# A change to a kernel

A Trainium2 kernel in Tile for eight cores. Each change is traced through the code before it is run; then its result is given, and at the end why.

## The inputs

From the reference program:

~~~python
D_MODEL = 2048
BATCH = 1
SEQ = 256
DEPTH = 2
HEAD_DIM = 128
FOX_HEADS = 8
DSA_HEADS = 8
IDX_HEADS = 16
IDX_DIM = 64
IDX_TOPK_MAX = 256
SWA_HEADS = 32
SWA_KV_HEADS = 4
SWA_HEAD_DIM = 64
SWA_WINDOW = 128
Q_BLOCK = 128
DSA_Q_BLOCK = 64
ROPE_THETA = 10000.0
EPS = 1e-6
NEG = -1e30
FOX_W = FOX_HEADS * HEAD_DIM
DSA_W = DSA_HEADS * HEAD_DIM
SWA_W = SWA_HEADS * SWA_HEAD_DIM
SWA_KV_W = SWA_KV_HEADS * SWA_HEAD_DIM
EVEN_SPLITS = [FOX_W, FOX_W, FOX_W, FOX_W, FOX_HEADS,
               DSA_W, DSA_W, DSA_W, DSA_W,
               IDX_HEADS * IDX_DIM, IDX_DIM, IDX_HEADS]
EVEN_IN = sum(EVEN_SPLITS)
ODD_SPLITS = [SWA_W, SWA_KV_W, SWA_KV_W, SWA_W]
ODD_IN = sum(ODD_SPLITS)
N_EVEN = (DEPTH + 1) // 2
N_ODD = DEPTH // 2
kernel_name = "hybrid_fox_dsa_swa_gated"
_drawn_inputs = setup_float32
def setup_float32(seed: int = 0) -> dict:
    key = jax.random.key(0)
    ks = jax.random.split(key, 13)
    nrm = lambda k, shape, s: jax.random.normal(k, shape, jnp.float32) * s
    gain = lambda k, shape: 1.0 + 0.02 * jax.random.normal(k, shape, jnp.float32)
    return {
        "x": nrm(ks[0], (BATCH, SEQ, D_MODEL), 1.0),
        "norm_even": gain(ks[1], (N_EVEN, D_MODEL)),
        "w_in_even": nrm(ks[2], (N_EVEN, D_MODEL, EVEN_IN), D_MODEL ** -0.5),
        "b_f_even": nrm(ks[3], (N_EVEN, FOX_HEADS), 0.1),
        "g_qk_fox": gain(ks[4], (N_EVEN, 2, HEAD_DIM)),
        "g_qk_dsa": gain(ks[5], (N_EVEN, 2, HEAD_DIM)),
        "g_kidx": gain(ks[6], (N_EVEN, IDX_DIM)),
        "w_out_even": nrm(ks[7], (N_EVEN, FOX_W + DSA_W, D_MODEL), (FOX_W + DSA_W) ** -0.5),
        "norm_odd": gain(ks[8], (N_ODD, D_MODEL)),
        "w_in_odd": nrm(ks[9], (N_ODD, D_MODEL, ODD_IN), D_MODEL ** -0.5),
        "g_qk_swa": gain(ks[10], (N_ODD, 2, SWA_HEAD_DIM)),
        "sinks": nrm(ks[11], (N_ODD, SWA_HEADS), 0.5),
        "w_out_odd": nrm(ks[12], (N_ODD, SWA_W, D_MODEL), SWA_W ** -0.5),
    }
def setup_float32(seed=0):
    import zlib
    import numpy as np
    out = dict(_drawn_inputs(seed))
    spreads = {}
    factors = {'norm_even': 3.835,
     'b_f_even': 4.288,
     'g_qk_fox': 8.0,
     'g_qk_dsa': 8.0,
     'g_kidx': 6.165,
     'norm_odd': 8.0,
     'g_qk_swa': 8.0,
     'sinks': 33.726}
    for name, (base, spread) in spreads.items():
        noise = np.random.default_rng([zlib.crc32(name.encode()), seed]).standard_normal(out[name].shape)
        drawn = base * np.exp(spread * noise) if base else spread * noise
        out[name] = __import__('jax').numpy.asarray(drawn.astype(out[name].dtype))
    for name, factor in factors.items():
        out[name] = (out[name] * factor).astype(out[name].dtype)
    return out
def setup_inputs():
    return {k: jnp.asarray(v).astype(jnp.bfloat16) for k, v in setup_float32(0).items()}
~~~

## The kernel

This version passes the check below. Parts that the changes do not touch are left out, as marked.

~~~python
import numpy as np
import ml_dtypes
import concourse.bass as bass
from concourse import mybir
F32 = mybir.dt.float32
F32R = mybir.dt.float32r
BF = mybir.dt.bfloat16
F16 = mybir.dt.float16
ALU = mybir.AluOpType
ACT = mybir.ActivationFunctionType
AX = mybir.AxisListType
EPS = 1e-6
NEG = -1e30
# ... lines 14 to 22 left out
    triu = (i[:, None] <= i[None, :]).astype(np.float32)
# ... lines 24 to 32 left out
    c128, s128 = tab(128)
    shared = np.concatenate([ident, triu, sel, c64.reshape(128, 128), s64.reshape(128, 128)], 1)
    per, perb = [], []
    causal = np.where(i[None, :] <= i[:, None], 0.0, NEG).astype(np.float32)
# ... lines 37 to 41 left out
        own = np.zeros((128, 256), np.float32)
# ... lines 43 to 54 left out
def kernel(tc, ins, outs):
    nc = tc.nc
    V, S, G, T = nc.vector, nc.scalar, nc.gpsimd, nc.tensor
    shared_np, per_np, perb_np, ident_np = _consts()
    d_shared = nc.inline_tensor(shared_np, name="cst_shared")
    d_per = nc.inline_tensor(per_np, name="cst_per")
# ... lines 61 to 64 left out
    def bulk(out, in_, depth=3):
        d = nc.sync.dma_start(out=out, in_=in_)
        if len(hist) >= depth:
            tc.add_manual_dep(
                d.ins, hist[-depth].ins.name,
                mybir.DependencyInfo(mybir.DependencyClass.Sync, mybir.DependencyReason.DATA),
                reason="dma pacing")
        hist.append(d)
        return d
    from contextlib import ExitStack
    with ExitStack() as es:
        cp = es.enter_context(tc.sbuf_pool(name="cp", bufs=1))
        wk = es.enter_context(tc.sbuf_pool(name="wk", bufs=2))
        ps = es.enter_context(tc.psum_pool(name="ps", bufs=2))
        def acc(shape=(128, 512), dt=F32):
            return ps.tile(list(shape), dt, name="acc", tag="acc", bufs=4)
        def tp(shape, dt):
# ... lines 82 to 87 stand in the diff
        gx = cp.tile([16, 128], BF, name="gx")
        ld(out=gx[:], in_=ins["norm_even"][0].rearrange("(a b) -> a b", b=128))
        x = [cp.tile([128, 2, 512], BF, name=f"x{c}", tag=f"shA{c}") for c in range(4)]
        xin = ins["x"][0].rearrange("(t p) d -> p t d", p=128)
        pid = nc.sync.partition_id()
        W1 = ins["w_in_even"][0].rearrange("(kt p) n -> p kt n", p=128)
        W2 = ins["w_in_odd"][0].rearrange("(kt p) n -> p kt n", p=128)
# ... lines 95 to 97 left out
        def load_wi(c):
            sl = slice(c * 4, (c + 1) * 4)
# ... lines 100 to 108 left out
        cper = cp.tile([128, 900], F32, name="cper")
        ld(out=cper[:, 0:132], in_=d_per[bass.ds(pid, 1), :, 0:132].rearrange("a p f -> p (a f)"))
        cs = cp.tile([128, 544], F32, name="cs")
        ld(out=cs[:], in_=d_shared[:, :])
        gki = cp.tile([128, 64], BF, name="gki")
        ld(out=gki[:], in_=ins["g_kidx"][0:1, :].partition_broadcast(128))
# ... lines 115 to 130 stand in the diff
            for e in range(2):
                bulk(wv[c][:, e * 4:e * 4 + 4, 0:256], W1[:, c * 8 + e * 4:c * 8 + e * 4 + 4, bass.ds(hoff + 2048, 256)])
            ld(out=wv[c][:, :, 256:258], in_=W1[:, sl, bass.ds((pid % 4) * 2 + 4096, 2)])
        bfb = cp.tile([128, 2], BF, name="bfb")
        ld(out=bfb[:], in_=ins["b_f_even"][0:1, bass.ds((pid % 4) * 2, 2)].partition_broadcast(128))
        cpb = cp.tile([128, 384], BF, name="cpb")
        ld(out=cpb[:], in_=d_perb[bass.ds(pid, 1), :, :].rearrange("a p f -> p (a f)"))
        wg = [cp.tile([128, 4, 256], BF, name=f"wg{c}", tag=f"shD{c}") for c in range(4)]
        for c in range(4):
            bulk(wg[c][:], W1[:, c * 4:(c + 1) * 4, bass.ds(hoff + 3072, 256)])
        gsw = cp.tile([128, 128], BF, name="gsw")
        ld(out=gsw[:], in_=ins["g_qk_swa"].rearrange("a b c -> a (b c)")[0:1, :].partition_broadcast(128))
        snk = cp.tile([128, 4], BF, name="snk")
        ld(out=snk[:], in_=ins["sinks"][0:1, bass.ds(pid * 4, 4)].partition_broadcast(128))
        xo = cp.tile([128, 2, 256], BF, name="xo")
        bulk(xo[:], xin[:, :, bass.ds(pid * 256, 256)])
# ... lines 147 to 158 stand in the diff
        woo = [cp.tile([128, 4, 256], BF, name=f"woo{c}", tag=f"shD{c}") for c in range(4)]
        for c in range(4):
            bulk(woo[c][:], ins["w_out_odd"][0].rearrange("(kt p) n -> p kt n", p=128)[:, c * 4:(c + 1) * 4, :])
        rq = cp.tile([128, 3, 8, 16], F32, name="rq")
        rk = cp.tile([128, 8, 32], F32, name="rk")
        mrecv = cp.tile([128, 2, 256], BF, name="mrecv")
        yall = [cp.tile([128, 8, 2, 128], F16, name=f"yall{t}") for t in range(2)]
        xall = [cp.tile([128, 8, 256], F16, name=f"xall{t}") for t in range(2)]
# ... lines 167 to 173 left out
        def bcast(dst, src, **kw):
            s = next(sems)
            n = cc.remote_dma_broadcast_einops(dst, src, remote_sem=s, **kw)
            cc.wait_inc(s, n, acquire=[dst])
        S.preload_act_table_set("natural_log_exp_and_others")
        identF = cs[:, 0:128]
        triu = cs[:, 128:256]
        selc = cs[:, 256:288]
# ... lines 182 to 184 left out
        f_negc, f_dsa, f_fox = cper[:, 128:129], cper[:, 129:130], cper[:, 130:131]
        c128 = cper[:, 132:388].rearrange("p (t d) -> p t d", t=2)
        s128 = cper[:, 388:644].rearrange("p (t d) -> p t d", t=2)
        mown = cper[0:32, 644:900]
        win0, causal, fI = cpb[:, 0:128], cpb[:, 128:256], cpb[:, 256:384]
        pid_v = V.partition_id()
# ... lines 191 to 193 left out
        ones = cp.tile([128, 128], F32, name="ones")
# ... lines 195 to 197 left out
        identH = cp.tile([128, 128], F16, name="identH")
        G.tensor_copy(out=identH[:], in_=identB[:])
        gxp = sp([128, 16], BF)
        T.transpose(gxp[:], gx[:], identB[0:16, 0:16])
        gxT = cp.tile([128, 16], F32, name="gxT")
        V.tensor_copy(out=gxT[:], in_=gxp[:])
        xh = cp.tile([128, 16, 256], F16, name="xh")
        xl = cp.tile([128, 16, 128], F16, name="xl", tag="shF")
        xr = [cp.tile([128, 4, 256], F32R, name=f"xr{c}", tag=f"shE{c}") for c in range(4)]
        ssx = cp.tile([128, 2, 4], F32, name="ssx")
        own = bass.ds((pid_v % 2) * 128, 128)
        xps = []
        for c in range(4):
            xp = acc((128, 4, 256), BF)
            xps.append(xp)
# ... lines 213 to 235 stand in the diff
            T.matmul(u[:], lhsT=xh[:, kt, ownt], rhs=wi[kt // 4][:, kt % 4, :], start=(kt == 0), stop=False)
            T.matmul(u[:], lhsT=xl[:, kt, :], rhs=wi[kt // 4][:, kt % 4, :], start=False, stop=(kt == 15))
        msx = cp.tile([128, 2], F32, name="msx")
        V.tensor_reduce(out=msx[:], in_=ssx[:], axis=AX.X, op=ALU.add)
        V.tensor_scalar(out=msx[:], in0=msx[:], scalar1=1.0 / 2048, scalar2=EPS, op0=ALU.mult, op1=ALU.add)
        epsx = cp.tile([128, 2], F32, name="epsx")
# ... lines 242 to 254 stand in the diff
        S.activation(out=rik[:], in_=rik[:], func=ACT.Ln, scale=1.0 / 64, bias=epso[:])
        S.activation(out=rik[:], in_=rik[:], func=ACT.Exp, scale=-0.5)
        z = cp.tile([128, 388], F32, name="z")
        t2 = wk.tile([128, 4, 2, 32], F32, name="t2", bufs=1)
        uq = u[:, 0:256].rearrange("p (h f d) -> p h f d", h=4, f=2)
        V.tensor_tensor(out=z[:, 0:256].rearrange("p (h d) -> p h d", h=4), in0=u[:, 0:256].rearrange("p (h d) -> p h d", h=4),
# ... lines 261 to 263 left out
        V.tensor_copy(out=z[:, 384:388], in_=u[:, bass.ds((pid_v // 2) * 4 + 320, 4)])
        V.tensor_tensor(out=z[:, 0:256], in0=z[:, 0:256], in1=t2[:].rearrange("p a b d -> p (a b d)"), op=ALU.add)
        t3 = wk.tile([128, 2, 64], F32, name="t3", bufs=1)
        V.scalar_tensor_tensor(out=t3[:, 0], in0=u[:, 256:320], scalar=rik[:], in1=gc[:, 0], op0=ALU.mult, op1=ALU.mult)
        V.scalar_tensor_tensor(out=t3[:, 1, 0:32], in0=u[:, 288:320], scalar=rik[:], in1=gc[:, 1, 0:32], op0=ALU.mult, op1=ALU.mult)
        V.scalar_tensor_tensor(out=t3[:, 1, 32:64], in0=u[:, 256:288], scalar=rik[:], in1=gc[:, 1, 32:64], op0=ALU.mult, op1=ALU.mult)
        V.tensor_tensor(out=z[:, 256:384].rearrange("p (a d) -> p a d", a=2),
                        in0=t3[:, 0].unsqueeze(1).to_broadcast([128, 2, 64]),
                        in1=t3[:, 1].unsqueeze(1).to_broadcast([128, 2, 64]), op=ALU.add)
        payk = cp.tile([128, 32], F32, name="payk")
        def idx_exchange():
            zp = sp([128, 4, 128])
            T.transpose(zp[:, 0], z[:, 0:128], identF)
            T.transpose(zp[:, 1], z[:, 128:256], identF)
            T.transpose(zp[0:4, 3], z[:, 384:388], identF)
# ... lines 279 to 413 stand in the diff
            G.tensor_copy(out=gw2[:, :, f], in_=g5[:, :, 1 - f])
        A2 = cp.tile([128, 2, 5, 64], F32, name="A2", tag="shE0")
        B2 = cp.tile([128, 2, 5, 64], F32, name="B2", tag="shE1")
        for t in range(2):
            for q, hs in ((0, slice(0, 4)), (1, slice(4, 5))):
                n = hs.stop - hs.start
                for dst, gg, tab in ((A2, gsw[:, 64 * q:64 * q + 64], c64[:, t]),
# ... lines 421 to 499 stand in the diff
            for m in range(2):
                T.matmul(op[:, m], lhsT=xo[:, t, m * 128:(m + 1) * 128], rhs=identB[:], start=True, stop=False)
                for kt in range(16):
                    T.matmul(op[:, m], lhsT=woe[kt // 4][:, kt % 4, m * 128:(m + 1) * 128], rhs=yall[t][:, kt // 2, kt % 2, :],
                             start=False, stop=(kt == 15))
            xpay = cp.tile([128, 2, 128], F16, name=f"xpay{t}")
# ... lines 506 to 509 left out
            qp = sp([128, 1])
# ... lines 511 to 516 left out
            S.copy(out=xh1[:], in_=op[:])
            x1h[t] = xh1
        qkT2 = [cp.tile([128, 3, 128], F16, name=f"qkT2{t}") for t in range(2)]
        v2 = [cp.tile([128, 64], F16, name=f"v2{t}") for t in range(2)]
        st2 = {}
# ... lines 522 to 528 stand in the diff
            V.tensor_scalar(out=ms[:], in0=ms[:], scalar1=1.0 / 2048, scalar2=EPS, op0=ALU.mult, op1=ALU.add)
            eps2 = wk.tile([128, 1], F32, name="eps2")
            V.tensor_scalar(out=eps2[:], in0=ms[:], scalar1=EPS, scalar2=None, op0=ALU.mult)
            rs2 = wk.tile([128, 1], F32, name="rs2")
            S.activation(out=rs2[:], in_=ms[:], func=ACT.Ln)
            S.activation(out=rs2[:], in_=rs2[:], func=ACT.Exp, scale=-0.5)
            dg = wk.tile([128, 128], F32, name="dg")
            V.tensor_scalar(out=dg[:], in0=identF, scalar1=rs2[:], scalar2=None, op0=ALU.mult)
            u5 = up[:, 0:320].rearrange("p (h f d) -> p h f d", h=5, f=2)
            ta = wk.tile([128, 320], F32, name="ta2")
            tb = wk.tile([128, 5, 2, 32], F32, name="tb2")
            sq = wk.tile([128, 320], F32, name="sq2")
# ... lines 541 to 551 left out
            V.tensor_tensor(out=ta[:, 256:320], in0=ta[:, 256:320], in1=tbf[:, 256:320], op=ALU.add)
            V.tensor_scalar(out=zz[:, 256:384].rearrange("p (a d) -> p a d", a=2), in0=ta[:, 256:320].unsqueeze(1).to_broadcast([128, 2, 64]),
                            scalar1=r5[:, 4:5], scalar2=None, op0=ALU.mult)
            V.tensor_scalar(out=r5[:], in0=r5[:], scalar1=0.125, scalar2=None, op0=ALU.mult)
            S.activation(out=v2[t][:], in_=up[:, 320:384], func=ACT.Copy, scale=rs2[:])
# ... lines 557 to 562 stand in the diff
                    T.matmul(gp[:, m], lhsT=wg2[kt // 4][:, kt % 4, m * 128:(m + 1) * 128],
                             rhs=xall[t][:, kt // 2, (kt % 2) * 128:(kt % 2) * 128 + 128], start=(kt == 0), stop=(kt == 15))
# ... lines 565 to 582 stand in the diff
            n = 128 * (t + 1)
            zp = tp([128, 3, 128], F16)
            for m in (2, 0, 1):
                T.transpose(zp[:, m], d["zz"][:, m * 128:(m + 1) * 128], identH[:])
            V.tensor_copy(out=qkT2[t][:], in_=zp[:])
            S2 = [sp([128, 2, n]) for j in range(2)]
            for j in range(2):
                for m in range(2):
                    for kt in range(t + 1):
                        o = S2[j][:, m, kt * 128:(kt + 1) * 128]
                        T.matmul(o, lhsT=identB[:], rhs=causal if kt == t else win0, start=True, stop=False)
                        T.matmul(o, lhsT=qkT2[t][64 * j:64 * j + 64, m, :],
                                 rhs=qkT2[kt][64 * j:64 * j + 64, 2, :], start=False, stop=True)
            d["S"] = S2
        def soft2(t):
# ... lines 598 to 601 left out
            mx = wk.tile([128, 4], F32, name="mx2")
            den = wk.tile([128, 4], F32, name="den2")
            esk = wk.tile([128, 4], F32, name="esk")
            mv = mx[:].rearrange("p (m j) -> p j m", j=2)
            for j in range(2):
                V.tensor_reduce(out=mv[:, j], in_=d["S"][j][:], axis=AX.X, op=ALU.max)
# ... lines 608 to 610 left out
                for m in range(2):
                    hh = 2 * m + j
                    S.activation(out=P2[:, hh, 0:n], in_=d["S"][j][:, m], func=ACT.Exp, scale=r5[:, hh:hh + 1], bias=mx[:, hh:hh + 1],
                                 accum_out=den[:, hh:hh + 1])
# ... lines 615 to 621 left out
        def pv2(t):
            d = st2[t]
            PTp = tp([128, 4, 2, 128], F16)
            for hh in range(4):
                for kt in range(t + 1):
                    T.transpose(PTp[:, hh, kt], d["P"][:, hh, kt * 128:(kt + 1) * 128], identH[:])
            PT = wk.tile([128, 4, 2, 128], F16, name="PT2", tag="wr", bufs=4)
            S.copy(out=PT[:, 0:2, 0:t + 1], in_=PTp[:, 0:2, 0:t + 1])
            V.tensor_copy(out=PT[:, 2:4, 0:t + 1], in_=PTp[:, 2:4, 0:t + 1])
            Op = acc([128, 2, 128])
            for hh in range(4):
                m, j = hh // 2, hh % 2
                for kt in range(t + 1):
                    T.matmul(Op[64 * j:64 * j + 64, m], lhsT=v2[kt][:], rhs=PT[:, hh, kt], start=(kt == 0), stop=(kt == t))
            y2p = cp.tile([128, 2, 128], F16, name=f"y2p{t}")
            V.tensor_tensor(out=y2p[:], in0=Op[:], in1=d["gt"][:], op=ALU.mult)
            bcast(y2all[t][:], y2p[:], repeat="R p h q -> S p R h q")
        out = outs[0][0]
        def final(t):
            fp = acc((128, 256))
            for m in range(2):
                T.matmul(fp[:, m * 128:(m + 1) * 128], lhsT=x1h[t][:, m], rhs=identH[:], start=(m == 0), stop=False)
            for kt in range(16):
                T.matmul(fp[:], lhsT=y2all[t][:, kt // 2, kt % 2, :], rhs=woo[kt // 4][:, kt % 4, :], start=False, stop=(kt == 15))
            opay = cp.tile([128, 256], BF, name=f"opay{t}")
# ... lines 647 to 667 stand in the diff
~~~

## The check

Each version is built for the chip and then run in the instruction-level simulator with its race detector on. The run must end, and the outputs must be finite and agree with the reference within bounds. A version can fail by a data race, a semaphore race, a deadlock, NaN or inf, wrong values, a read of memory that it has not written, or a refusal by the build. The simulator fills memory that was never written with NaN and refuses most reads of bytes that still belong to an earlier tile. Tile gives a tile its slot at its first write; tiles of one tag take their slots in the order in which the code first writes them, while other ready work may be reordered; a deadlock over slots is found when the kernel is built. The race detector takes semaphore waits and drains, with what follows from them, as order. Queue order serves between TensorE's matmuls and transposes, except in the row-tile case below; on another engine it does not order a compute instruction's write after an earlier compute instruction's read, whatever the distance. It also counts as data races, when nothing orders them, two engines on one PSUM bank and 32-partition quadrant, reads included; two matmuls from different row tiles of one tiling mode into one bank and quadrant; and two Pool instructions in which different Q7 cores both read or both write the same 16 partitions, the cores being counted from each operand's start partition. A wait on an engine's compute instruction covers its earlier compute instructions. Most reads of SBUF or PSUM bytes last written under another tensor's name are refused, padding included.

## Change 1, to the kernel above

~~~diff
--- before.py
+++ after.py
@@ -82,6 +82,8 @@
             return ps.tile(list(shape), dt, name="tp", tag="tp", bufs=2)
         def sp(shape, dt=F32):
             return ps.tile(list(shape), dt, name="sps", tag="s", bufs=2)
+        E_ = mybir.EngineType
+        es.enter_context(tc.manual_schedule(engines={E_.PE, E_.DVE, E_.Activation, E_.Pool, E_.SP}))
         ld = nc.sync.dma_start
         identB = cp.tile([128, 128], BF, name="identB")
         ld(out=identB[:], in_=d_ident[:, :])
@@ -115,16 +117,20 @@
         go = cp.tile([2, 128], BF, name="go")
         ld(out=go[:], in_=ins["norm_odd"][0:1, bass.ds(pid * 256, 256)].rearrange("a (m p) -> (a m) p", p=128))
         hoff = (pid // 4) * 4104 + (pid % 4) * 256
-        wqk = [cp.tile([128, 2, 512], BF, name=f"wqk{c}", tag=f"shC{c}") for c in range(8)]
-        gqf = cp.tile([128, 256], BF, name="gqf")
-        gqd = cp.tile([128, 256], BF, name="gqd")
-        for c in range(8):
+        wqk4 = [cp.tile([128, 2, 2, 512], BF, name=f"wqk{c}", tag=f"shG{c}") for c in range(4)]
+        wqk = [wqk4[c // 2][:, c % 2] for c in range(8)]
+        for c in range(5):
+            q4, k0, k1 = ((0, 0, 2), (0, 2, 4), (1, 0, 4), (2, 0, 4), (3, 0, 4))[c]
             for j in range(2):
-                bulk(wqk[c][:, :, j * 256:(j + 1) * 256],
-                     W1[:, c * 2:(c + 1) * 2, bass.ds(hoff + j * 1024, 256)])
-        ld(out=cper[:, 132:900], in_=d_per[bass.ds(pid, 1), :, 132:900].rearrange("a p f -> p (a f)"))
-        ld(out=gqf[:], in_=ins["g_qk_fox"].rearrange("a b c -> a (b c)")[0:1, :].partition_broadcast(128))
-        ld(out=gqd[:], in_=ins["g_qk_dsa"].rearrange("a b c -> a (b c)")[0:1, :].partition_broadcast(128))
+                bulk(wqk4[q4][:].rearrange("p a b c -> p (a b) c")[:, k0:k1, j * 256:(j + 1) * 256],
+                     W1[:, q4 * 4 + k0:q4 * 4 + k1, bass.ds(hoff + j * 1024, 256)])
+            if c == 2:
+                ld(out=cper[:, 132:900], in_=d_per[bass.ds(pid, 1), :, 132:900].rearrange("a p f -> p (a f)"))
+            if c == 3:
+                gqf = cp.tile([128, 256], BF, name="gqf")
+                ld(out=gqf[:], in_=ins["g_qk_fox"].rearrange("a b c -> a (b c)")[0:1, :].partition_broadcast(128))
+                gqd = cp.tile([128, 256], BF, name="gqd")
+                ld(out=gqd[:], in_=ins["g_qk_dsa"].rearrange("a b c -> a (b c)")[0:1, :].partition_broadcast(128))
         wv = [cp.tile([128, 8, 258], BF, name=f"wv{c}") for c in range(2)]
         for c in range(2):
             sl = slice(c * 8, (c + 1) * 8)
@@ -147,12 +153,12 @@
         woe = [cp.tile([128, 4, 256], BF, name=f"woe{c}", tag=f"shA{c}") for c in range(4)]
         for c in range(4):
             bulk(woe[c][:], ins["w_out_even"][0].rearrange("(kt p) n -> p kt n", p=128)[:, c * 4:(c + 1) * 4, :])
-        w2 = [cp.tile([128, 2, 384], BF, name=f"w2{c}", tag=f"shC{c}") for c in range(8)]
-        for c in range(8):
-            sl = slice(c * 2, (c + 1) * 2)
+        w2 = [cp.tile([128, 4, 384], BF, name=f"w2{c}", tag=f"shG{c}") for c in range(4)]
+        for c in range(4):
+            sl = slice(c * 4, (c + 1) * 4)
             bulk(w2[c][:, :, 0:256], W2[:, sl, bass.ds(pid * 256, 256)])
-            bulk(w2[c][:, :, 256:320], W2[:, sl, bass.ds((pid // 2) * 64 + 2048, 64)])
-            bulk(w2[c][:, :, 320:384], W2[:, sl, bass.ds((pid // 2) * 64 + 2304, 64)])
+            for j in range(2):
+                bulk(w2[c][:, :, 256 + 64 * j:320 + 64 * j], W2[:, sl, bass.ds((pid // 2) * 64 + 2048 + 256 * j, 64)])
         wg2 = [cp.tile([128, 4, 256], BF, name=f"wg2{c}", tag=f"shB{c}") for c in range(4)]
         for c in range(4):
             bulk(wg2[c][:], W2[:, c * 4:(c + 1) * 4, bass.ds(pid * 256 + 2560, 256)])
@@ -213,23 +219,39 @@
             for j in range(4):
                 for t in range(2):
                     T.transpose(xp[:, j, t * 128:(t + 1) * 128], x[c][:, t, j * 128:(j + 1) * 128], identB[:])
-        for c in range(4):
-            xp = xps[c]
+        def ssq(c):
+            jk2 = wk.tile([128, 512], BF, name="jk2", bufs=1)
+            V.tensor_tensor_reduce(out=jk2[:], in0=x[c][:, 1, :], in1=x[c][:, 1, :], scale=1.0, scalar=0.0,
+                                   op0=ALU.mult, op1=ALU.add, accum_out=ssx[:, 1, c:c + 1])
+        def xevac(c):
             for j in range(4):
                 kt = c * 4 + j
-                S.activation(out=xr[c][:, j, :], in_=xp[:, j, :], func=ACT.Identity, scale=gxT[:, kt:kt + 1])
+                if c == 3 and j >= 2:
+                    V.tensor_scalar(out=xr[c][:, j, :], in0=xps[c][:, j, :], scalar1=gxT[:, kt:kt + 1], scalar2=None, op0=ALU.mult)
+                else:
+                    S.activation(out=xr[c][:, j, :], in_=xps[c][:, j, :], func=ACT.Identity, scale=gxT[:, kt:kt + 1])
                 if j % 2 == 1:
                     G.tensor_copy(out=xh[:, kt - 1:kt + 1, :], in_=xr[c][:, j - 1:j + 1, :])
+        def xlow(c):
             for j in range(4):
                 kt = c * 4 + j
-                V.scalar_tensor_tensor(out=xl[:, kt, :], in0=xp[:, j, own], scalar=gxT[:, kt:kt + 1],
+                V.scalar_tensor_tensor(out=xl[:, kt, :], in0=xps[c][:, j, own], scalar=gxT[:, kt:kt + 1],
                                        in1=xh[:, kt, own], op0=ALU.mult, op1=ALU.subtract)
+        ssq(0)
+        ssq(1)
+        xevac(0)
+        xevac(1)
+        xlow(0)
+        ssq(2)
+        xevac(2)
+        xlow(1)
+        xevac(3)
+        xlow(2)
+        xlow(3)
+        ssq(3)
         for c in range(4):
             jk = wk.tile([128, 512], BF, name="jk", bufs=1)
             S.activation(out=jk[:], in_=x[c][:, 0, :], func=ACT.Square, accum_out=ssx[:, 0, c:c + 1])
-            jk2 = wk.tile([128, 512], BF, name="jk2", bufs=1)
-            V.tensor_tensor_reduce(out=jk2[:], in0=x[c][:, 1, :], in1=x[c][:, 1, :], scale=1.0, scalar=0.0,
-                                   op0=ALU.mult, op1=ALU.add, accum_out=ssx[:, 1, c:c + 1])
         ownt = bass.ds((pid_t % 2) * 128, 128)
         u = sp([128, 336])
         for kt in range(16):
@@ -242,13 +264,13 @@
         V.tensor_scalar(out=epsx[:], in0=msx[:], scalar1=EPS, scalar2=None, op0=ALU.mult)
         epso = cp.tile([128, 1], F32, name="epso")
         V.tensor_copy(out=epso[:], in_=epsx[:, bass.ds(pid_v % 2, 1)])
-        rsx = cp.tile([128, 2], F32, name="rsx")
-        S.activation(out=rsx[:], in_=msx[:], func=ACT.Ln)
-        S.activation(out=rsx[:], in_=rsx[:], func=ACT.Exp, scale=-0.5)
         gc = cp.tile([128, 2, 64], F32, name="gc")
         V.tensor_tensor(out=gc[:, 0], in0=gki[:], in1=co64, op=ALU.mult)
         V.tensor_tensor(out=gc[:, 1, 0:32], in0=gki[:, 32:64], in1=so64[:, 0:32], op=ALU.mult)
         V.tensor_tensor(out=gc[:, 1, 32:64], in0=gki[:, 0:32], in1=so64[:, 32:64], op=ALU.mult)
+        rsx = cp.tile([128, 2], F32, name="rsx")
+        S.activation(out=rsx[:], in_=msx[:], func=ACT.Ln)
+        S.activation(out=rsx[:], in_=rsx[:], func=ACT.Exp, scale=-0.5)
         rik = cp.tile([128, 1], F32, name="rik")
         jk3 = cp.tile([128, 64], F32, name="jk3")
         S.activation(out=jk3[:], in_=u[:, 256:320], func=ACT.Square, accum_out=rik[:])
@@ -279,135 +301,236 @@
             T.transpose(zp[:, 2], z[:, 256:384], identF)
             S.copy(out=pay[:, 0:2], in_=zp[:, 0:2])
             V.tensor_copy(out=pay[0:4, 2], in_=zp[0:4, 3])
+            V.tensor_copy(out=payk[:], in_=zp[:, 2, bass.ds((pid_v // 2) * 32, 32)])
             bcast(rq[:], pay[:], rearrange="R p t (S i) -> S p t R i", sizes={"i": 16})
-            V.tensor_copy(out=payk[:], in_=zp[:, 2, bass.ds((pid_v // 2) * 32, 32)])
             bcast(rk[:], payk[:], repeat="R p f -> S p R f")
+        qk_ps = [acc() for t in range(2)]
+        wrs = {}
+        def conv(c):
+            wr = wrs[c] = wk.tile([128, 2, 512], F32R, name="wr", bufs=4)
+            if c in (0, 1, 2):
+                G.tensor_copy(out=wr[:], in_=wqk[c])
+            elif c in (5, 7):
+                V.tensor_copy(out=wr[:], in_=wqk[c])
+            else:
+                S.copy(out=wr[:], in_=wqk[c])
+        def qkmm(c):
+            for k in range(2):
+                kt = c * 2 + k
+                for t in range(2):
+                    T.matmul(qk_ps[t][:], lhsT=xr[kt // 4][:, kt % 4, t * 128:(t + 1) * 128], rhs=wrs[c][:, k, :],
+                             start=(kt == 0), stop=(kt == 15))
+        gsel = cp.tile([128, 256], F32, name="gsel")
+        gsl2 = cp.tile([128, 2, 2, 64], F32, name="gsl2")
+        A1 = cp.tile([128, 2, 2, 128], F32, name="A1")
+        B1 = cp.tile([128, 2, 2, 128], F32, name="B1")
+        def tables1():
+            V.tensor_scalar(out=gsl2[:].rearrange("p a b d -> p (a b d)"), in0=gqd[:], scalar1=f_dsa, scalar2=None, op0=ALU.mult)
+            V.scalar_tensor_tensor(out=gsel[:], in0=gqf[:], scalar=f_fox, in1=gsl2[:].rearrange("p a b d -> p (a b d)"),
+                                   op0=ALU.mult, op1=ALU.add)
+            gs4 = gsel[:].rearrange("p (q f d) -> p q f d", q=2, f=2)
+            for f in range(2):
+                V.tensor_copy(out=gsl2[:, :, f], in_=gs4[:, :, 1 - f])
+            for t in range(2):
+                V.tensor_tensor(out=A1[:, t], in0=gsel[:].rearrange("p (q d) -> p q d", q=2),
+                                in1=c128[:, t].unsqueeze(1).to_broadcast([128, 2, 128]), op=ALU.mult)
+                V.tensor_tensor(out=B1[:, t], in0=gsl2[:].rearrange("p q f d -> p q (f d)"),
+                                in1=s128[:, t].unsqueeze(1).to_broadcast([128, 2, 128]), op=ALU.mult)
+        conv(0)
+        qkmm(0)
+        conv(1)
+        qkmm(1)
+        conv(2)
+        conv(3)
+        idx_exchange()
+        qkmm(2)
+        qkmm(3)
+        conv(4)
+        conv(5)
+        qkmm(4)
+        conv(7)
+        qkmm(5)
+        conv(6)
+        tables1()
+        dgs = []
+        for t in range(2):
+            dg = wk.tile([128, 128], F32, name="dg")
+            V.tensor_scalar(out=dg[:], in0=identF, scalar1=rsx[:, t:t + 1], scalar2=None, op0=ALU.mult)
+            dgs.append(dg)
         iws = cp.tile([128, 4], F32, name="iws")
         dsel = cp.tile([128, 4, 32], F32, name="dsel")
         rl = cp.tile([128, 2, 2, 256], F32, name="rl", tag="shF")
-        def idx_logits():
-            iwp = tp([128, 4], F32)
-            T.matmul(iwp[:], lhsT=rq[0:4, 2].rearrange("p a b -> p (a b)"), rhs=identF[0:4, 0:4], start=True, stop=True)
-            V.tensor_copy(out=iws[:], in_=iwp[:])
-            V.tensor_tensor(out=dsel[:], in0=selc.unsqueeze(1).to_broadcast([128, 4, 32]),
-                            in1=iws[:].unsqueeze(2).to_broadcast([128, 4, 32]), op=ALU.mult)
-            for j in range(2):
-                lp = sp([128, 2, 256])
-                for pr in range(2):
-                    for t in range(2):
-                        T.matmul(lp[:, pr, t * 128:(t + 1) * 128], lhsT=rq[64 * j:64 * j + 64, pr].rearrange("p a b -> p (a b)"),
-                                 rhs=rk[64 * j:64 * j + 64, :, :].rearrange("p (b t) i -> p t b i", t=2)[:, t], start=True, stop=True)
-                if j == 0:
-                    S.activation(out=rl[:, j], in_=lp[:], func=ACT.Relu)
-                else:
-                    V.tensor_scalar(out=rl[:, j], in0=lp[:], scalar1=0.0, scalar2=None, op0=ALU.max)
+        iwp = tp([128, 4], F32)
+        T.matmul(iwp[:], lhsT=rq[0:4, 2].rearrange("p a b -> p (a b)"), rhs=identF[0:4, 0:4], start=True, stop=True)
+        gop = tp([128, 2], BF)
+        T.transpose(gop[:], go[:], identB[0:2, 0:2])
+        lps = []
+        for j in range(2):
+            lp = sp([128, 2, 256])
+            lps.append(lp)
+            for pr in range(2):
+                for t in range(2):
+                    T.matmul(lp[:, pr, t * 128:(t + 1) * 128], lhsT=rq[64 * j:64 * j + 64, pr].rearrange("p a b -> p (a b)"),
+                             rhs=rk[64 * j:64 * j + 64, :, :].rearrange("p (b t) i -> p t b i", t=2)[:, t], start=True, stop=True)
+        V.tensor_copy(out=iws[:], in_=iwp[:])
+        V.tensor_tensor(out=dsel[:], in0=selc.unsqueeze(1).to_broadcast([128, 4, 32]),
+                        in1=iws[:].unsqueeze(2).to_broadcast([128, 4, 32]), op=ALU.mult)
+        goT = cp.tile([128, 2], F32, name="goT")
+        V.tensor_copy(out=goT[:], in_=gop[:])
+        S.activation(out=rl[:, 0], in_=lps[0][:], func=ACT.Relu)
+        V.tensor_scalar(out=rl[:, 1], in0=lps[1][:], scalar1=0.0, scalar2=None, op0=ALU.max)
+        qkmm(6)
+        qkmm(7)
         sc = cp.tile([32, 256], F32, name="sc")
-        def idx_score():
-            scp = sp([32, 256])
-            for n in range(4):
-                j, pr = n // 2, n % 2
-                T.matmul(scp[:], lhsT=dsel[:, 2 * pr + j], rhs=rl[:, j, pr], start=(n == 0), stop=(n == 3))
-            V.tensor_tensor(out=sc[:], in0=scp[:], in1=mown, op=ALU.add)
-        qk_ps = [acc() for t in range(2)]
-        for c in range(8):
-            wr = wk.tile([128, 2, 512], F32R, name="wr", bufs=4)
-            if c in (0, 2):
-                G.tensor_copy(out=wr[:], in_=wqk[c][:])
-            elif c in (5, 7):
-                V.tensor_copy(out=wr[:], in_=wqk[c][:])
-            else:
-                S.copy(out=wr[:], in_=wqk[c][:])
-            for k in range(2):
-                kt = c * 2 + k
-                for t in range(2):
-                    T.matmul(qk_ps[t][:], lhsT=xr[kt // 4][:, kt % 4, t * 128:(t + 1) * 128], rhs=wr[:, k, :],
-                             start=(kt == 0), stop=(kt == 15))
-            if c == 2:
-                idx_exchange()
-            if c == 5:
-                idx_logits()
-        idx_score()
-        gsel = cp.tile([128, 256], F32, name="gsel")
-        gsl2 = cp.tile([128, 2, 2, 64], F32, name="gsl2")
-        G.tensor_scalar(out=gsl2[:].rearrange("p a b d -> p (a b d)"), in0=gqd[:], scalar1=f_dsa, scalar2=None, op0=ALU.mult)
-        G.tensor_scalar(out=gsel[:], in0=gqf[:], scalar1=f_fox, scalar2=None, op0=ALU.mult)
-        G.tensor_tensor(out=gsel[:], in0=gsel[:], in1=gsl2[:].rearrange("p a b d -> p (a b d)"), op=ALU.add)
-        gs4 = gsel[:].rearrange("p (q f d) -> p q f d", q=2, f=2)
-        for f in range(2):
-            G.tensor_copy(out=gsl2[:, :, f], in_=gs4[:, :, 1 - f])
-        A1 = cp.tile([128, 2, 2, 128], F32, name="A1")
-        B1 = cp.tile([128, 2, 2, 128], F32, name="B1")
+        scp = sp([32, 256])
+        for n in range(4):
+            j, pr = n // 2, n % 2
+            T.matmul(scp[:], lhsT=dsel[:, 2 * pr + j], rhs=rl[:, j, pr], start=(n == 0), stop=(n == 3))
+        V.tensor_tensor(out=sc[:], in0=scp[:], in1=mown, op=ALU.add)
+        rsB = cp.tile([128, 256], F32, name="rsB")
+        rbp = sp([128, 256])
         for t in range(2):
-            G.tensor_tensor(out=A1[:, t], in0=gsel[:].rearrange("p (q d) -> p q d", q=2),
-                            in1=c128[:, t].unsqueeze(1).to_broadcast([128, 2, 128]), op=ALU.mult)
-            G.tensor_tensor(out=B1[:, t], in0=gsl2[:].rearrange("p q f d -> p q (f d)"),
-                            in1=s128[:, t].unsqueeze(1).to_broadcast([128, 2, 128]), op=ALU.mult)
+            T.matmul(rbp[:, t * 128:(t + 1) * 128], lhsT=ones[:], rhs=dgs[t][:], start=True, stop=True)
         qkT = [cp.tile([128, 4, 128], F32R, name=f"qkT{t}") for t in range(2)]
-        tas = {}
-        def qk_post(t, E):
+        uns, tas = {}, {}
+        def qk_norm(t):
             uu = qk_ps[t]
-            u4 = uu[:].rearrange("p (h f d) -> p h f d", h=4, f=2)
-            sq = wk.tile([128, 512], F32, name="sq")
-            S.activation(out=sq[:], in_=uu[:], func=ACT.Square)
-            ta = tas[t] = wk.tile([128, 4, 128], F32, name="ta")
-            tb = wk.tile([128, 4, 2, 64], F32, name="tb")
-            for q in range(2):
-                E.tensor_tensor(out=ta[:, 2 * q:2 * q + 2], in0=uu[:, 256 * q:256 * q + 256].rearrange("p (h d) -> p h d", h=2),
-                                in1=A1[:, t, q].unsqueeze(1).to_broadcast([128, 2, 128]), op=ALU.mult)
-                yield
-            for q in range(2):
-                for f in range(2):
-                    E.tensor_tensor(out=tb[:, 2 * q:2 * q + 2, f], in0=u4[:, 2 * q:2 * q + 2, 1 - f],
-                                    in1=B1[:, t, q, 64 * f:64 * f + 64].unsqueeze(1).to_broadcast([128, 2, 64]), op=ALU.mult)
-                yield
-            E.tensor_tensor(out=ta[:], in0=ta[:], in1=tb[:].rearrange("p h f d -> p h (f d)"), op=ALU.add)
-            yield
             r4 = wk.tile([128, 4], F32, name="r4")
-            V.tensor_reduce(out=r4[:], in_=sq[:].rearrange("p (h d) -> p h d", h=4), axis=AX.X, op=ALU.add)
+            sq = wk.tile([128, 128], F32, name="sq")
+            for h in range(4):
+                S.activation(out=sq[:], in_=uu[:, h * 128:(h + 1) * 128], func=ACT.Square, accum_out=r4[:, h:h + 1])
             S.activation(out=r4[:], in_=r4[:], func=ACT.Ln, scale=1.0 / 128, bias=epsx[:, t:t + 1])
             S.activation(out=r4[:], in_=r4[:], func=ACT.Exp, scale=-0.5)
+            un = uns[t] = wk.tile([128, 4, 128], F32, name="un")
             for h in range(4):
-                S.activation(out=ta[:, h], in_=ta[:, h], func=ACT.Copy, scale=r4[:, h:h + 1])
-            yield
+                S.activation(out=un[:, h], in_=uu[:, h * 128:(h + 1) * 128], func=ACT.Copy, scale=r4[:, h:h + 1])
+        def qk_rope(t, E):
+            un = uns[t]
+            u4 = un[:].rearrange("p h (f d) -> p h f d", f=2)
+            ta = tas[t] = wk.tile([128, 4, 128], F32, name="ta")
+            tb = wk.tile([128, 4, 2, 64], F32, name="tb", bufs=1)
+            for q in range(2):
+                hs = slice(2 * q, 2 * q + 2)
+                E.tensor_tensor(out=ta[:, hs], in0=un[:, hs], in1=A1[:, t, q].unsqueeze(1).to_broadcast([128, 2, 128]), op=ALU.mult)
+                for f in range(2):
+                    E.tensor_tensor(out=tb[:, hs, f], in0=u4[:, hs, 1 - f],
+                                    in1=B1[:, t, q, 64 * f:64 * f + 64].unsqueeze(1).to_broadcast([128, 2, 64]), op=ALU.mult)
+                E.tensor_tensor(out=ta[:, hs], in0=ta[:, hs], in1=tb[:, hs].rearrange("p h f d -> p h (f d)"), op=ALU.add)
         def qk_tr(t):
             qp = tp([128, 4, 128], F32)
             for h in range(4):
                 T.transpose(qp[:, h], tas[t][:, h], identF)
-            V.tensor_copy(out=qkT[t][:], in_=qp[:])
+            S.copy(out=qkT[t][:], in_=qp[:])
+        vs = [cp.tile([128, 256], F16, name=f"vs{t}") for t in range(2)]
         lf = cp.tile([128, 2, 2], F32, name="lf")
-        ab = cp.tile([128, 2, 2], F32, name="ab")
         afs = cp.tile([128, 2, 2], F32, name="afs")
-        def forget():
-            V.tensor_scalar(out=ab[:], in0=afs[:], scalar1=-1.0, scalar2=None, op0=ALU.mult)
-            V.tensor_tensor(out=ab[:], in0=ab[:], in1=afs[:], op=ALU.max)
-            S.activation(out=ab[:], in_=ab[:], func=ACT.Exp, scale=-1.0)
-            S.activation(out=ab[:], in_=ab[:], func=ACT.Ln, bias=1.0)
-            yield
-            V.scalar_tensor_tensor(out=lf[:], in0=afs[:], scalar=0.0, in1=ab[:], op0=ALU.min, op1=ALU.subtract)
-            V.tensor_scalar(out=lf[:], in0=lf[:], scalar1=f_negc, scalar2=None, op0=ALU.mult)
-            yield
-        def run(g):
-            for _ in g:
-                pass
-        vs = [cp.tile([128, 256], F16, name=f"vs{t}") for t in range(2)]
-        for t in range(2):
+        def vproj(t):
             vp = acc((128, 258))
             for kt in range(16):
                 T.matmul(vp[:], lhsT=xh[:, kt, t * 128:(t + 1) * 128], rhs=wv[kt // 8][:, kt % 8, :], start=(kt == 0), stop=(kt == 15))
             S.activation(out=vs[t][:], in_=vp[:, 0:256], func=ACT.Copy, scale=rsx[:, t:t + 1])
-            V.scalar_tensor_tensor(out=afs[:, t, :], in0=vp[:, 256:258], scalar=rsx[:, t:t + 1], in1=bfb[:], op0=ALU.mult, op1=ALU.add)
-        import itertools
-        side = itertools.chain(qk_post(0, V), qk_post(1, V), forget())
+            S.activation(out=afs[:, t], in_=vp[:, 256:258], func=ACT.Copy, scale=rsx[:, t:t + 1])
+        def forget(t):
+            ab = wk.tile([128, 2], F32, name="ab")
+            G.tensor_tensor(out=afs[:, t], in0=afs[:, t], in1=bfb[:], op=ALU.add)
+            S.activation(out=ab[:], in_=afs[:, t], func=ACT.Abs)
+            S.activation(out=ab[:], in_=ab[:], func=ACT.Exp, scale=-1.0)
+            S.activation(out=ab[:], in_=ab[:], func=ACT.Ln, bias=1.0)
+            G.tensor_scalar(out=lf[:, t], in0=afs[:, t], scalar1=0.0, scalar2=None, op0=ALU.min)
+            G.tensor_tensor(out=lf[:, t], in0=lf[:, t], in1=ab[:], op=ALU.subtract)
+            G.tensor_scalar(out=lf[:, t], in0=lf[:, t], scalar1=f_negc, scalar2=None, op0=ALU.mult)
+        gate = cp.tile([128, 2, 2, 128], F32, name="gate", tag="shE2")
+        gps = {}
+        def gproj(t, h):
+            if t not in gps:
+                gps[t] = acc((128, 2, 128))
+            for kt in range(16):
+                T.matmul(gps[t][:, h], lhsT=wg[kt // 4][:, kt % 4, h * 128:(h + 1) * 128], rhs=xh[:, kt, t * 128:(t + 1) * 128],
+                         start=(kt == 0), stop=(kt == 15))
+        def silu(dst, src, rows):
+            V.tensor_tensor(out=dst, in0=src, in1=rows.unsqueeze(1).to_broadcast([128, 2, 128]), op=ALU.mult)
+            ge = wk.tile([128, 2, 128], F32, name="ge")
+            G.tensor_scalar(out=ge[:], in0=dst, scalar1=-40.0, scalar2=None, op0=ALU.max)
+            S.activation(out=ge[:], in_=ge[:], func=ACT.Exp, scale=-1.0)
+            S.activation(out=ge[:], in_=ge[:], func=ACT.Ln, bias=1.0)
+            S.activation(out=ge[:], in_=ge[:], func=ACT.Exp, scale=-1.0)
+            G.tensor_tensor(out=dst, in0=dst, in1=ge[:], op=ALU.mult)
+        Sps = {}
+        def scores1(t):
+            n = 128 * (t + 1)
+            s_ = Sps[t] = acc((128, 2, n))
+            for kt in range(t + 1):
+                for h in range(2):
+                    o = s_[:, h, kt * 128:(kt + 1) * 128]
+                    l0 = lf[:, 0, h:h + 1].to_broadcast([128, 128])
+                    T.matmul(o, lhsT=qkT[t][:, h], rhs=qkT[kt][:, 2 + h], start=True, stop=False)
+                    if kt == t:
+                        T.matmul(o, lhsT=identB[:], rhs=causal, start=False, stop=False)
+                    if kt == 0:
+                        T.matmul(o, lhsT=l0, rhs=triu, start=False, stop=False)
+                    else:
+                        T.matmul(o, lhsT=l0, rhs=ones[:], start=False, stop=False)
+                        T.matmul(o, lhsT=lf[:, 1, h:h + 1].to_broadcast([128, 128]), rhs=triu, start=False, stop=False)
+                    T.matmul(o, lhsT=fI, rhs=mrecv[:, t, kt * 128:(kt + 1) * 128], start=False, stop=True)
+        Pts = {}
+        def softmax1(t):
+            n = 128 * (t + 1)
+            Pt = Pts[t] = wk.tile([128, 2, 256], F16, name="Pt")
+            mx = wk.tile([128, 2], F32, name="mx")
+            den = wk.tile([128, 2], F32, name="den")
+            V.tensor_reduce(out=mx[:], in_=Sps[t][:], axis=AX.X, op=ALU.max)
+            V.tensor_scalar(out=mx[:], in0=mx[:], scalar1=-(128.0 ** -0.5), scalar2=None, op0=ALU.mult)
+            for h in range(2):
+                S.activation(out=Pt[:, h, 0:n], in_=Sps[t][:, h], func=ACT.Exp, scale=128.0 ** -0.5, bias=mx[:, h:h + 1], accum_out=den[:, h:h + 1])
+            V.reciprocal(out=den[:], in_=den[:])
+            for h in range(2):
+                V.tensor_scalar(out=Pt[:, h, 0:n], in0=Pt[:, h, 0:n], scalar1=den[:, h:h + 1], scalar2=None, op0=ALU.mult)
+        def ptr1(t):
+            PTp = tp([128, 2, 2, 128], F16)
+            for h in range(2):
+                for kt in range(t + 1):
+                    T.transpose(PTp[:, h, kt], Pts[t][:, h, kt * 128:(kt + 1) * 128], identH[:])
+            PT = Pts[t, "T"] = wk.tile([128, 2, 2, 128], F16, name="PT")
+            V.tensor_copy(out=PT[:, :, 0:t + 1], in_=PTp[:, :, 0:t + 1])
+        def pv1(t):
+            PT = Pts[t, "T"]
+            Op = sp([128, 2, 128])
+            for h in range(2):
+                for kt in range(t + 1):
+                    T.matmul(Op[:, h], lhsT=vs[kt][:, h * 128:(h + 1) * 128], rhs=PT[:, h, kt], start=(kt == 0), stop=(kt == t))
+            ypay = cp.tile([128, 2, 128], F16, name=f"ypay{t}")
+            V.tensor_tensor(out=ypay[:], in0=Op[:], in1=gate[:, t], op=ALU.mult)
+            bcast(yall[t][:], ypay[:], repeat="R p h q -> S p R h q")
+        qk_norm(0)
+        S.copy(out=rsB[:], in_=rbp[:])
+        qk_rope(0, G)
+        vproj(0)
+        qk_norm(1)
+        gproj(0, 0)
+        gproj(0, 1)
         for r in range(8):
             m8 = wk.tile([32, 8], F32, name="m8")
             V.max(out=m8[:], in_=sc[:])
-            next(side, None)
             V.match_replace(out=sc[:], in_to_replace=m8[:], in_values=sc[:], imm_value=-3.0e38)
-            next(side, None)
         mk = cp.tile([32, 256], BF, name="mk")
         V.tensor_scalar(out=mk[:], in0=sc[:], scalar1=-2.0e38, scalar2=NEG, op0=ALU.is_gt, op1=ALU.mult)
+        forget(0)
         bcast(mrecv[:], mk[:], repeat="R (t i) k -> S (R i) t k", sizes={"t": 2})
-        run(side)
+        qk_tr(0)
+        silu(gate[:, 0], gps[0][:], rsB[:, 0:128])
+        qk_rope(1, V)
+        scores1(0)
+        softmax1(0)
+        vproj(1)
+        forget(1)
+        ptr1(0)
+        gproj(1, 0)
+        pv1(0)
+        qk_tr(1)
+        gproj(1, 1)
+        scores1(1)
+        softmax1(1)
+        silu(gate[:, 1], gps[1][:], rsB[:, 128:256])
         gw2 = cp.tile([128, 2, 2, 32], F32, name="gw2")
         g5 = gsw[:].rearrange("p (q f d) -> p q f d", q=2, f=2)
         for f in range(2):
@@ -421,79 +544,13 @@
                                      (B2, gw2[:, q].rearrange("p f d -> p (f d)"), s64[:, t])):
                     G.tensor_tensor(out=dst[:, t, hs], in0=gg.unsqueeze(1).to_broadcast([128, n, 64]),
                                     in1=tab.unsqueeze(1).to_broadcast([128, n, 64]), op=ALU.mult)
+            if t == 0:
+                ptr1(1)
+                pv1(1)
         nsink = cp.tile([128, 4], F32, name="nsink")
         G.tensor_scalar(out=nsink[:], in0=snk[:], scalar1=-1.0, scalar2=None, op0=ALU.mult)
         sinkF = cp.tile([128, 4], F32, name="sinkF")
         G.tensor_copy(out=sinkF[:], in_=snk[:])
-        rsB = cp.tile([128, 256], F32, name="rsB")
-        rbp = sp([128, 256])
-        for t in range(2):
-            dg = wk.tile([128, 128], F32, name="dg")
-            V.tensor_scalar(out=dg[:], in0=identF, scalar1=rsx[:, t:t + 1], scalar2=None, op0=ALU.mult)
-            T.matmul(rbp[:, t * 128:(t + 1) * 128], lhsT=ones[:], rhs=dg[:], start=True, stop=True)
-        S.copy(out=rsB[:], in_=rbp[:])
-        gop = tp([128, 2], BF)
-        T.transpose(gop[:], go[:], identB[0:2, 0:2])
-        goT = cp.tile([128, 2], F32, name="goT")
-        V.tensor_copy(out=goT[:], in_=gop[:])
-        gp = acc((128, 2, 256))
-        def gproj(h):
-            for kt in range(16):
-                T.matmul(gp[:, h], lhsT=wg[kt // 4][:, kt % 4, h * 128:(h + 1) * 128], rhs=xh[:, kt, :], start=(kt == 0), stop=(kt == 15))
-        gproj(0)
-        qk_tr(0)
-        gproj(1)
-        qk_tr(1)
-        Sp = []
-        for t in range(2):
-            n = 128 * (t + 1)
-            s_ = acc((128, 2, n))
-            Sp.append(s_)
-            for h in range(2):
-                for kt in range(t + 1):
-                    o = s_[:, h, kt * 128:(kt + 1) * 128]
-                    l0 = lf[:, 0, h:h + 1].to_broadcast([128, 128])
-                    if kt == 0:
-                        T.matmul(o, lhsT=l0, rhs=triu, start=True, stop=False)
-                    else:
-                        T.matmul(o, lhsT=l0, rhs=ones[:], start=True, stop=False)
-                        T.matmul(o, lhsT=lf[:, 1, h:h + 1].to_broadcast([128, 128]), rhs=triu, start=False, stop=False)
-                    if kt == t:
-                        T.matmul(o, lhsT=identB[:], rhs=causal, start=False, stop=False)
-                    T.matmul(o, lhsT=qkT[t][:, h], rhs=qkT[kt][:, 2 + h], start=False, stop=False)
-                    T.matmul(o, lhsT=fI, rhs=mrecv[:, t, kt * 128:(kt + 1) * 128], start=False, stop=True)
-        gate = cp.tile([128, 2, 256], F32, name="gate", tag="shE2")
-        ge = cp.tile([128, 2, 256], F32, name="ge", tag="shE3")
-        V.tensor_tensor(out=gate[:], in0=gp[:], in1=rsB[:].unsqueeze(1).to_broadcast([128, 2, 256]), op=ALU.mult)
-        G.tensor_scalar(out=ge[:], in0=gate[:], scalar1=-40.0, scalar2=None, op0=ALU.max)
-        S.activation(out=ge[:], in_=ge[:], func=ACT.Exp, scale=-1.0)
-        S.activation(out=ge[:], in_=ge[:], func=ACT.Ln, bias=1.0)
-        S.activation(out=ge[:], in_=ge[:], func=ACT.Exp, scale=-1.0)
-        G.tensor_tensor(out=gate[:], in0=gate[:], in1=ge[:], op=ALU.mult)
-        def attn1(t):
-            n = 128 * (t + 1)
-            Pt = wk.tile([128, 2, 256], F16, name="Pt")
-            mx = wk.tile([128, 2], F32, name="mx")
-            den = wk.tile([128, 2], F32, name="den")
-            V.tensor_reduce(out=mx[:], in_=Sp[t][:], axis=AX.X, op=ALU.max)
-            V.tensor_scalar(out=mx[:], in0=mx[:], scalar1=-(128.0 ** -0.5), scalar2=None, op0=ALU.mult)
-            for h in range(2):
-                S.activation(out=Pt[:, h, 0:n], in_=Sp[t][:, h], func=ACT.Exp, scale=128.0 ** -0.5, bias=mx[:, h:h + 1], accum_out=den[:, h:h + 1])
-            V.reciprocal(out=den[:], in_=den[:])
-            PTp = tp([128, 2, 2, 128], F16)
-            for h in range(2):
-                V.tensor_scalar(out=Pt[:, h, 0:n], in0=Pt[:, h, 0:n], scalar1=den[:, h:h + 1], scalar2=None, op0=ALU.mult)
-                for kt in range(t + 1):
-                    T.transpose(PTp[:, h, kt], Pt[:, h, kt * 128:(kt + 1) * 128], identH[:])
-            PT = wk.tile([128, 2, 2, 128], F16, name="PT")
-            V.tensor_copy(out=PT[:, :, 0:t + 1], in_=PTp[:, :, 0:t + 1])
-            Op = sp([128, 2, 128])
-            for h in range(2):
-                for kt in range(t + 1):
-                    T.matmul(Op[:, h], lhsT=vs[kt][:, h * 128:(h + 1) * 128], rhs=PT[:, h, kt], start=(kt == 0), stop=(kt == t))
-            ypay = cp.tile([128, 2, 128], F16, name=f"ypay{t}")
-            V.tensor_tensor(out=ypay[:], in0=Op[:], in1=gate[:, :, t * 128:(t + 1) * 128], op=ALU.mult)
-            bcast(yall[t][:], ypay[:], repeat="R p h q -> S p R h q")
         x1h = {}
         def outproj1(t):
             op = acc((128, 2, 128))
@@ -522,7 +579,7 @@
         def qkv2(t):
             up = acc((128, 384))
             for kt in range(16):
-                T.matmul(up[:], lhsT=xall[t][:, kt // 2, (kt % 2) * 128:(kt % 2) * 128 + 128], rhs=w2[kt // 2][:, kt % 2, :],
+                T.matmul(up[:], lhsT=xall[t][:, kt // 2, (kt % 2) * 128:(kt % 2) * 128 + 128], rhs=w2[kt // 4][:, kt % 4, :],
                          start=(kt == 0), stop=(kt == 15))
             ms = wk.tile([128, 1], F32, name="ms")
             V.tensor_reduce(out=ms[:], in_=sall[t][:, :, 0], axis=AX.X, op=ALU.add)
@@ -557,6 +614,10 @@
             st2[t] = dict(zz=zz, r5=r5, dg=dg)
         def gate2(t):
             d = st2[t]
+            rb2 = tp([128, 128], F32)
+            T.matmul(rb2[:], lhsT=ones[:], rhs=d["dg"][:], start=True, stop=True)
+            rsB2 = d["rsB2"] = wk.tile([128, 128], F32, name="rsB2")
+            S.copy(out=rsB2[:], in_=rb2[:])
             gp = acc((128, 2, 128))
             for m in range(2):
                 for kt in range(16):
@@ -565,18 +626,8 @@
             d["gp"] = gp
         def gate2b(t):
             d = st2[t]
-            rb2 = sp([128, 128])
-            T.matmul(rb2[:], lhsT=ones[:], rhs=d["dg"][:], start=True, stop=True)
-            rsB2 = wk.tile([128, 128], F32, name="rsB2")
-            S.copy(out=rsB2[:], in_=rb2[:])
             gt = wk.tile([128, 2, 128], F32, name="gt2")
-            g2 = wk.tile([128, 2, 128], F32, name="ge2")
-            V.tensor_tensor(out=gt[:], in0=d["gp"][:], in1=rsB2[:].unsqueeze(1).to_broadcast([128, 2, 128]), op=ALU.mult)
-            G.tensor_scalar(out=g2[:], in0=gt[:], scalar1=-40.0, scalar2=None, op0=ALU.max)
-            S.activation(out=g2[:], in_=g2[:], func=ACT.Exp, scale=-1.0)
-            S.activation(out=g2[:], in_=g2[:], func=ACT.Ln, bias=1.0)
-            S.activation(out=g2[:], in_=g2[:], func=ACT.Exp, scale=-1.0)
-            G.tensor_tensor(out=gt[:], in0=gt[:], in1=g2[:], op=ALU.mult)
+            silu(gt[:], d["gp"][:], d["rsB2"][:])
             d["gt"] = gt
         def scores2(t):
             d = st2[t]
@@ -647,21 +698,19 @@
             V.tensor_copy(out=opay[:], in_=fp[:])
             bcast(oall[t][:], opay[:], repeat="R p f -> S p R f")
             nc.sync.dma_start(out=out[t * 128:(t + 1) * 128, :].rearrange("p (r f) -> p r f", r=8), in_=oall[t][:])
-        attn1(0)
-        attn1(1)
         outproj1(0)
         outproj1(1)
         qkv2(0)
         gate2(0)
+        scores2(0)
+        soft2(0)
+        gate2b(0)
         qkv2(1)
-        scores2(0)
-        gate2b(0)
-        soft2(0)
+        pv2(0)
         gate2(1)
         scores2(1)
-        pv2(0)
         gate2b(1)
+        final(0)
         soft2(1)
         pv2(1)
-        final(0)
         final(1)
~~~

### Trace

1. Hunks in order.
 - `tc.manual_schedule` for PE, DVE, Activation, Pool and SP.
 - `wqk` becomes four [128,2,2,512] tiles, tag shG, with eight views. The `cper`, `gqf` and `gqd` loads move between the weight loads.
 - `w2` becomes four [128,4,384] tiles, tag shG.
 - The x evacuation splits into `ssq`, `xevac` and `xlow`. DVE writes two slices of `xr[3]`.
 - `rsx` moves below `gc`, and `payk` goes before the first broadcast.
 - The first layer's middle is rewritten: `conv`/`qkmm`, tables on DVE, index logits, `qk_norm`/`qk_rope`, `forget(t)`, per-token-tile `gproj`, `silu`, `scores1`, `softmax1`, `ptr1`, `pv1`. Tags touched include acc, s, tp, wr, shE2 and shF.
 - Layer two: `w2` index, `rb2` from s to tp and into `gate2`, shared `silu`, new tail order.

2. Weight layout. `(0,0,2),(0,2,4),(1,0,4),(2,0,4),(3,0,4)` covers contraction tiles 0-1, 2-3, 4-7, 8-11 and 12-15. View `wqk[c]` is `wqk4[c // 2][:, c % 2]`: c=0 gives tiles 0,1; c=3 gives tile 1, a=1, hence 6,7; c=7 gives 14,15. `qkmm` uses `kt = c * 2 + k`. The two agree. In `w2`, j=0 writes 256:320 from 2048 and j=1 writes 320:384 from 2304, the old values. `w2[kt // 4][:, kt % 4, :]` fits.

3. Does an SP queue in written order block? `woe` (shA) waits for reads of `x`. `w2` (shG) waits for all `conv` reads. `wg2` (shB) presumably waits for `wi`. `woo` (shD) waits for `gproj(1, 1)`. All data those instructions need from SP is loaded earlier in the text, `wg` and `cper` included. The pacing edges point backwards. The one printed SP instruction after `woo` is the output store. A broadcast issued from SP would sit behind `woo`, while `gproj(1, 1)` sits on PE behind `scores1(0)`, which needs `mrecv`. That would be a cycle, but the definition of `cc` is left out and no printed line places a send on SP.

4. Evacuation. DVE order is ssq0, ssq1, xlow0, ssq2, xlow1, two `xr[3]` slices, xlow2, xlow3, ssq3. ScalarE runs xevac 0 to 3, then the squares. Pool's `xh` copy for j=3 reads what DVE just wrote. DVE and ScalarE both read bank `xps[3]`: is that a collision? Tile serialises two engines on the same bank of one tensor, so it closes. A bf16 PSUM read is legal for VectorE, and the output is SBUF in F32R, as `conv` on DVE already writes.

5. Slots of wr, four. First writes run 0,1,2,3,4,5,7,6. `conv(4)` needs slot 0, freed by `qkmm(0)`; `conv(5)` needs `qkmm(1)`. `conv(7)` needs `qkmm(2)`, which precedes it on PE behind the `zp` transposes; those need `z`, earlier on DVE. `conv(6)` needs `qkmm(3)`. `qkmm(6)` and `qkmm(7)` come after both. No wait points forward.

6. Slots of s, two. Printed order is gxp, u, zp, lp0, lp1, scp, rbp, Op(0), Op(1), the outproj `qp`s, S2 pairs. lp1 needs zp read by the `pay` and `payk` copies, earlier on ScalarE and DVE. scp needs lp0 freed by Relu. rbp needs lp1 freed by the max, written before scp on DVE. Op(1) needs rbp freed by `S.copy(out=rsB[:]...)`, which comes after `qk_norm(0)` on ScalarE and needs only `qk_ps`. `qkmm(6)` and `qkmm(7)`, the last writers of `qk_ps`, sit before scp on PE and wait only for `conv(6)` and `conv(7)`. The chain closes.

7. Slots of acc, four. xps0..3; then qk_ps0, qk_ps1, vp0, gps0; s0, vp1, gps1, s1. s0, vp1 and gps1 need the slots of `qk_ps` and vp0, freed by `qk_norm(0)`, `qk_norm(1)` and the `vs` and `afs` copies, earlier on ScalarE. s1 needs gps0 freed by the first `silu` multiply, before `qk_rope(1, V)` on DVE. Layer two: op0, op1, up0, gp0, up1, Op2(0), gp1, fp0, Op2(1), fp1. fp0 needs gp0, read in `gate2b(0)`, earlier. No forward wait is found.

8. Slots of tp, two. iwp, gop, qp0, PTp0, qp1, PTp1, rb2(0), zp(0), PTp2(0), rb2(1), zp(1), PTp2(1). Each is emptied two places earlier: iwp by `iws`, gop by `goT`, rb2(0) by `S.copy(out=rsB2...)`. Closed.

9. Cross-engine order with remote waits. `forget(0)` alternates Pool and ScalarE, with Pool's minimum depending only on `afs`. Suppose the remote waits stand on Pool: rq and rk wait after `conv(2)`, and their payloads come from ScalarE and DVE copies that need no later Pool work. `mrecv` waits after `qk_rope(0, G)` and `forget(0)`; `mk` is made on DVE and needs no later Pool work. `ypay0` needs `silu(gate[:, 0])`, earlier on Pool. No Pool instruction is asked for something behind its own wait.

10. Reused bytes. `gate` takes shE2 after `xr[2]`, last read in `qkmm(5)`. Each half is written by `silu` before `pv1(t)` reads it. `rl` follows `xl` in shF, after the u matmuls. Single-slot `tb` passes from Pool's rope to DVE's, a Tile release. In `tables1`, DVE overwrites `gsl2` after reading it; queue order alone would not order this, but Tile tracks the write-after-read and supplies the wait.

11. Values. The old code roped, then scaled per head by `r4`; the new code scales into `un`, then ropes. The rope is linear, so the result is equal. `accum_out` sums each head's squares over 128 columns. `ACT.Abs` replaces max(x,-x); the Trainium skill (ScalarE: Activation LUTs) says cheap functions such as abs appear in every set, so the loaded set serves. In `scores1` every slice `o` starts with `start=True` and completes before the next slice starts; by the skill's PSUM page a start clears bits, not data, so finished slices in the bank survive. The two `gproj` halves are likewise complete groups. `silu` repeats the old formula, with rows along tokens.

12. Legality and space. Pool operands in `forget`, `silu` and `qk_rope` are SBUF. Per partition, un adds 4096 bytes, sq falls by 3072, tb by 2048, and the weights stay at 16384. Space does not grow.

13. Weighing. Values, layouts and slot chains close on the printed lines. The riskiest new access is the SP queue holding `woo` behind `gproj(1, 1)`; only the final store is printed after it. Next is DVE beside ScalarE on `xps[3]`, closed by Tile's same-bank ordering. The remaining doubt is the hidden engine of the broadcasts. The forecast is a pass.

Verdict before the run: it passes the check (chance of passing: 70 in 100).

### Result

The version passed the check.

## Why change 1 passed

A near version deadlocked:

~~~text
concourse.bass_interp.DeadlockException: Deadlock detected!
Tile sps_1193 (needed by I-1194, InstMatmult from kernel.py::624) is waiting for a slot of tag 's' of pool 'ps' (bufs=2); all of that tag's slots are held by sps_1175, sps_1176.
If the tiles on a line above must be live at the same time, raise bufs= for their tag or give some of them another tag.
Core 0, ins I-1196, InstTensorCopy from kernel.py::626 deadlocked waiting for instruction I-1194, InstMatmult from kernel.py::624 to complete in instruction I-1196
Core 0, ins I-1198, InstTensorTensor from kernel.py::449 deadlocked waiting for instruction I-1196, InstTensorCopy from kernel.py::626 to complete in instruction I-1198
[cut]
~~~

From that version to this one (the hunks that bear on the fault; 2 others are left out):

~~~diff
--- before.py
+++ after.py
@@ -613,4 +615,8 @@
         def gate2(t):
             d = st2[t]
+            rb2 = tp([128, 128], F32)
+            T.matmul(rb2[:], lhsT=ones[:], rhs=d["dg"][:], start=True, stop=True)
+            rsB2 = d["rsB2"] = wk.tile([128, 128], F32, name="rsB2")
+            S.copy(out=rsB2[:], in_=rb2[:])
             gp = acc((128, 2, 128))
             for m in range(2):
@@ -621,10 +627,6 @@
         def gate2b(t):
             d = st2[t]
-            rb2 = sp([128, 128])
-            T.matmul(rb2[:], lhsT=ones[:], rhs=d["dg"][:], start=True, stop=True)
-            rsB2 = wk.tile([128, 128], F32, name="rsB2")
-            S.copy(out=rsB2[:], in_=rb2[:])
             gt = wk.tile([128, 2, 128], F32, name="gt2")
-            silu(gt[:], d["gp"][:], rsB2[:])
+            silu(gt[:], d["gp"][:], d["rsB2"][:])
             d["gt"] = gt
         def scores2(t):
~~~

The tight place is the layer-two tail, issued in written order on each engine under `tc.manual_schedule`: `scores2(1)`, `gate2b(1)`, `final(0)`, `soft2(1)`. `S2 = [sp([128, 2, n]) for j in range(2)]` takes both slots of tag `s` (`bufs=2`). They are freed only by `soft2(1)`: the DVE max and the ScalarE Exp over `d["S"]`.

The near version asked for a third `s` tile in between, `rb2 = sp([128, 128])` in `gate2b`. Its matmul waits for a slot. `S.copy(out=rsB2[:], in_=rb2[:])` then blocks ScalarE and the `silu` multiply blocks DVE, so `soft2(1)` never starts. The message matches: sps_1193, needed by matmul I-1194, finds the slots held by sps_1175 and sps_1176 (likely `scores2(1)`'s pair, since `soft2(0)` precedes `gate2b(0)`). Copy I-1196 waits on I-1194, and I-1198, likely the `silu` multiply, on I-1196.

Here `rb2 = tp([128, 128], F32)` stands in `gate2`, before `scores2`, so no `s` tile is requested while the pair is live. The rule comes from the message (a tag's slots) and the code's order.

The starting kernel also had `gate2b` between `scores2` and `soft2` with an `s` tile; without `tc.manual_schedule`, ready softmax work could likely run ahead.

On a chip. No chip run of this version is shown, and a pass in the simulator leaves that open.

The trace in hindsight. The forecast was right, but the decisive hold was never traced. Step 6 lists "S2 pairs" and ends "The chain closes" without finding their release in `soft2`; step 8 places rb2 in tp without saying why that matters, and step 13 ranks other risks first.

Step 6 is also false in "needs only `qk_ps`" (`qk_norm` reads `epsx` too) and in "wait only for `conv(6)` and `conv(7)`" (those matmuls also read `xr[3]`). Neither changes the order.

The slot sequences of steps 5, 7 and 8 and the bytes of step 12 recount correctly. Step 9's supposition of waits on Pool was a guess: `cc.wait_inc(s, n, acquire=[dst])` holds no engine by default. Step 3's doubt rested on left-out lines; the pass settles that no such cycle arises.

To carry over. When a kernel moves to a manual schedule, list for each PSUM tag the tiles live between their writer and their last reader in the written order. Check that, once the live tiles fill all of that tag's slots, no further tile of that tag is requested before that reader on an engine the request would block.
